# A change to a kernel

A Trainium2 kernel in raw Bass for eight cores. Each change is traced through the code before it is run; then its result is given, and at the end why.

## The inputs

From the reference program:

~~~python
D_MODEL = 2048
BATCH = 4
SEQ = 2048
DEPTH = 1
CHUNK = 64
HGRN_WIDTH = D_MODEL // 2
HGRN_HEAD_DIM = 128
HGRN_HEADS = HGRN_WIDTH // HGRN_HEAD_DIM
GMLP_WIDTH = D_MODEL // 2
GMLP_CHUNK = 128
GMLP_HEADS = 8
GMLP_HEAD_DIM = GMLP_WIDTH // GMLP_HEADS
D_FF = 4 * D_MODEL
PLE_DIM = 256
EPS = 1e-6
kernel_name = "hybrid_hgrn2_gmlp_gated_block"
def setup_inputs(seed: int = 0) -> dict:
    key = jax.random.key(seed)
    ks = jax.random.split(key, 24)
    f32 = jnp.float32
    n_in = 4 * HGRN_WIDTH + 2 * GMLP_WIDTH + 2 * D_MODEL
    def nrm(k, shape, fan_in):
        return jax.random.normal(k, shape, f32) * (fan_in ** -0.5)
    def gain(k, shape):
        return 1.0 + 0.02 * jax.random.normal(k, shape, f32)
    return {
        "x": jax.random.normal(ks[0], (BATCH, SEQ, D_MODEL), f32),
        "p": jax.random.normal(ks[1], (DEPTH, BATCH, SEQ, PLE_DIM), f32),
        "norm_mix": gain(ks[2], (DEPTH, D_MODEL)),
        "w_in": nrm(ks[3], (DEPTH, D_MODEL, n_in), D_MODEL),
        "lb_logits": 0.1 * jax.random.normal(ks[4], (DEPTH + 1, HGRN_WIDTH), f32),
        "hgrn_norm": gain(ks[5], (DEPTH, HGRN_HEAD_DIM)),
        "w_a_out": nrm(ks[6], (DEPTH, HGRN_WIDTH, D_MODEL), HGRN_WIDTH),
        "gmlp_ln_g": gain(ks[7], (DEPTH, GMLP_WIDTH)),
        "gmlp_ln_b": 0.02 * jax.random.normal(ks[8], (DEPTH, GMLP_WIDTH), f32),
        "w_spatial": nrm(ks[9], (DEPTH, GMLP_HEADS, GMLP_CHUNK, GMLP_CHUNK), GMLP_CHUNK),
        "b_spatial": gain(ks[10], (DEPTH, GMLP_HEADS, GMLP_CHUNK)),
        "w_b_out": nrm(ks[11], (DEPTH, GMLP_WIDTH, D_MODEL), GMLP_WIDTH),
        "w_o": nrm(ks[12], (DEPTH, D_MODEL, D_MODEL), D_MODEL),
        "norm_ffn": gain(ks[13], (DEPTH, D_MODEL)),
        "w_ff1": nrm(ks[14], (DEPTH, D_MODEL, D_FF), D_MODEL),
        "w_ff2": nrm(ks[15], (DEPTH, D_FF, D_MODEL), D_FF),
        "norm_ple": gain(ks[16], (DEPTH, D_MODEL)),
        "w_ple_gate": nrm(ks[17], (DEPTH, D_MODEL, D_MODEL), D_MODEL),
        "w_ple_proj": nrm(ks[18], (DEPTH, PLE_DIM, D_MODEL), PLE_DIM),
        "norm_final": gain(ks[19], (D_MODEL,)),
    }
~~~

## The kernel

This version passes the check below. Parts that the changes do not touch are left out, as marked.

~~~python
from contextlib import ExitStack
import numpy as np
import concourse.bass as bass
import concourse.mybir as mybir
from concourse.bass_utils import run_bass_kernel_spmd
F32 = mybir.dt.float32
BF16 = mybir.dt.bfloat16
AF = mybir.ActivationFunctionType
ALU = mybir.AluOpType
D = 2048
T = 1024
NH = 8
EPS = 1e-6
NSLOT = 4
BLK = 4096
C_GMIX, C_GFFN, C_GPLE, C_GFIN, C_L0, C_L1, C_HN, C_LNG, C_LNB, C_ID, C_MASK, NCV = 0, 16, 32, 48, 64, 72, 80, 81, 89, 97, 225, 353
def weight_blocks():
    blks = []
    for k in range(2):
        blks.append(("w_in", k * 1024, 1024, [(4096, 512)]))
    for j in range(2, 4):
        blks.append(("w_in", 0, D, [(4096 + j * 256, 256)]))
    for a in range(2):
        for k in range(2):
            blks.append(("w_in", k * 1024, 1024, [(2048 + a * 512, 512)]))
    for h in range(NH):
        blks.append(("w_in", 0, D, [(1024 + h * 128, 128), (h * 128, 128)]))
        blks.append(("w_in", 0, D, [(3072 + h * 128, 128)]))
    for a in range(2):
        for k in range(2):
            blks.append(("w_in", k * 1024, 1024, [(5120 + a * 512, 512)]))
    for n in range(16):
        blks.append(("w_in", 0, D, [(6144 + n * 128, 128), (8192 + n * 128, 128)]))
        blks.append(("w_ab", 0, 1024, [(n * 128, 128)]))
    for j in range(8):
        blks.append(("w_o", 0, D, [(j * 256, 256)]))
    for q in range(4):
        for j in range(8):
            blks.append(("w_ff1", 0, D, [(q * 2048 + j * 256, 256)]))
        for j in range(8):
            blks.append(("w_ff2", q * 2048, D, [(j * 256, 256)]))
    blks.append(("w_ple_proj", 0, 256, [(0, 2048)]))
    for j in range(8):
        blks.append(("w_ple_gate", 0, D, [(j * 256, 256)]))
    return blks
NBLK = 4 + 4 + 16 + 4 + 32 + 8 + 64 + 1 + 8
# ... lines 47 to 63 left out
LOADS = load_order()
LOAD_AT = {what: i for i, (what, blk, n) in enumerate(LOADS)}
def pack_weights(ws):
    blks = weight_blocks()
    out = np.zeros((len(blks), 128, BLK), np.float32)
    for i, (name, r0, K, cols) in enumerate(blks):
# ... lines 70 to 77 left out
        W = ws[name]
# ... lines 79 to 82 left out
class Signal:
    def __init__(self, nc, marks, name, step=1):
        self.sem = nc.alloc_semaphore(name=name)
        self.step, self.value = step, 0
        self.marks = marks.setdefault(name, {})
    def on(self, *event):
        self.value += self.step
        self.marks[event] = self.value
        return self.sem, self.step
    def also(self, *event):
        self.marks[event] = self.value
    def after(self, *event):
        return self.sem, self.marks.get(event, 1)
def mixer_order():
    out = [("V", 1, i) for i in range(8)] + [("V", 0, i) for i in range(8)] + [("V", 2, i) for i in range(8)]
    values = [(i + j, a) for i in (0, 4) for a in range(2) for j in range(4)]
    for X in range(10):
        a, b = X - 2, X - 1
        for k in range(8):
            if 0 <= a < NH:
                out += [[("attn", a, 0), ("spre", a)], [("attn", a, 1), ("kv", a, 0)],
                        [("kv", a, 1), ("intra", a, 0), ("intra", a, 1)], [("inter", a, 0), ("inter", a, 1), ("sqo", a)],
                        [("on", a)], [], [], []][k]
            if k == 4:
                if 0 <= b < NH:
                    out.append(("ek", b))
                if 0 <= a < NH:
                    out.append(("oln", a))
                if 0 <= b < NH:
                    out.append(("decay", b))
                if 0 <= a < NH:
                    out.append(("onorm", a))
                if X < NH:
                    out.append(("logf", X))
            if 0 <= b < NH:
                out += [[], [], [], [], [], [], [("tk", b)], [("tkp", b)]][k]
            if X < NH:
                out.append([("fp", X, 0), ("fp", X, 1), ("f", X, 0), ("f", X, 1), ("q", X, 0), ("q", X, 1), ("g", X, 0),
                            ("g", X, 1)][k])
                if X == 5 and k < 7:
                    out += [("V", 3, k)] if k < 6 else [("V", 3, 6), ("V", 3, 7)]
            else:
                g = 8 * (X - 8) + k
                out.append(("v", *values[g]))
                if g == 1:
                    out.append(("wmask", 0))
                if g in (2, 3):
                    out.append(("bt", g - 2))
                if g >= 2 and values[g - 2][1]:
                    out.append(("vn", values[g - 2][0]))
                if g and values[g - 1][1]:
                    out.append(("vst", values[g - 1][0]))
                out += [("sp", h, 0) for h in {10: (0,), 12: (1, 2), 13: (3, 4), 14: (5, 6), 15: (7,)}.get(g, ())]
    out += [("vn", 6), ("vst", 7)]
    out.append(("vn", 7))
    return out
def emit(marks):
    nc = bass.Bass("TRN2", target_bir_lowering=False)
    xT_d = nc.dram_tensor("xT", [D, T], F32, kind="ExternalInput").ap()
    xpT_d = nc.dram_tensor("xpT", [D, T], F32, kind="ExternalInput").ap()
    pT_d = nc.dram_tensor("pT", [256, T], F32, kind="ExternalInput").ap()
    wb_d = nc.dram_tensor("wb", [NBLK, 128, BLK], F32, kind="ExternalInput").ap()
    cv_d = nc.dram_tensor("cvec", [128, NCV], F32, kind="ExternalInput").ap()
    bsp_d = nc.dram_tensor("bsprow", [1, 1024], F32, kind="ExternalInput").ap()
    wsp_d = nc.dram_tensor("wspT", [128, 1024], F32, kind="ExternalInput").ap()
    grow_d = nc.dram_tensor("gainrow", [1, D], F32, kind="ExternalInput").ap()
    out_d = nc.dram_tensor("outT", [128, 16384], F32, kind="ExternalOutput").ap()
    es = ExitStack()
    RX = es.enter_context(nc.sbuf_tensor("RX", [128, 16384], F32))
    RH = es.enter_context(nc.sbuf_tensor("RH", [128, 16384], BF16))
    RP = es.enter_context(nc.sbuf_tensor("RP", [128, 16384], BF16))
    RQ = es.enter_context(nc.sbuf_tensor("RQ", [128, 16384], BF16))
    RW = es.enter_context(nc.sbuf_tensor("RW", [128, NSLOT * BLK], BF16))
    RC = es.enter_context(nc.sbuf_tensor("RC", [128, 3712], F32))
    PS = [es.enter_context(nc.psum_tensor(f"ps{i}", [128, 512], F32)) for i in range(8)]
    PE = Signal(nc, marks, "pe_done")
    ACT = Signal(nc, marks, "act_done")
    DVE = Signal(nc, marks, "dve_done")
    POOL = Signal(nc, marks, "pool_done")
    CVL = Signal(nc, marks, "cv_loaded", 16)
    WL = [Signal(nc, marks, f"w_loaded{s}", 16) for s in range(NSLOT)]
    UL = [Signal(nc, marks, f"u_loaded{p}", 16) for p in range(6)]
    U2L = [Signal(nc, marks, f"u2_loaded{p}", 16) for p in range(2)]
    XL = [Signal(nc, marks, f"x_loaded{i}", 16) for i in range(9)]
    XPL = [Signal(nc, marks, f"xp_loaded{i}", 16) for i in range(8)]
    BSPL = Signal(nc, marks, "bsp_loaded", 16)
    WSPL = Signal(nc, marks, "wsp_loaded", 16)
    PPL = Signal(nc, marks, "pp_loaded", 16)
    PGL = [Signal(nc, marks, f"pg_loaded{j}", 16) for j in range(4, 8)]
    XRL = [Signal(nc, marks, f"xr_loaded{i}", 16) for i in range(8)]
    GRL = Signal(nc, marks, "gain_row_loaded", 16)
    PTL = Signal(nc, marks, "pt_loaded", 16)
    OUTL = Signal(nc, marks, "out_stored", 16)
    block = es.enter_context(nc.Block())
    def c3(ap, t=1024):
        return ap.rearrange("p (c t) -> p c t", t=t)
    XT = c3(RX[:, :])
    HT = c3(RH[:, :])
    RPv = c3(RP[:, :])
    RQv = c3(RQ[:, :])
    WS = [RW[:, s * BLK:(s + 1) * BLK] for s in range(NSLOT)]
    CV = RC[:, 0:NCV]
    RSTD = RC[:, 360:1384]
    RSTDH = [RSTD[:, 0:512], RSTD[:, 512:1024]]
    SQ = [RC[:, 1384 + i * 256:1384 + (i + 1) * 256].bitcast(BF16) for i in range(2)]
    ACC = RC[:, 1896:2920]
    RSTDP = [RC[:, 1896:2408], RC[:, 3200:3712]]
    RSTDPT = RC[:, 3136:3144]
    RMASK = RC[:, 2408:2920].bitcast(BF16)
    ONESB = RC[:, 2920:2984].bitcast(BF16)
    IDB = RC[:, 2984:3048].bitcast(BF16)
    LB = RC[:, 3048:3056]
    OML = RC[:, 3056:3064]
    LBM1 = RC[:, 3064:3072]
    STATS = [RC[:, 3072 + i * 32:3072 + (i + 1) * 32] for i in range(2)]
    MISC = RC[:, 3192:3200]
    EPSC = MISC[:, 1:2]
    MHALF = MISC[:, 2:3]
    MASKF = CV[:, C_MASK:C_MASK + 128]
    def half(hf):
        return slice(hf * 512, (hf + 1) * 512)
    XPIECES = [(0, 1), (1, 2)] + [(c, c + 2) for c in range(2, 16, 2)]
    UPIECES = [0, 2, 4, 8, 12, 14]
    def piece_of(c):
        return next(i for i, (c0, c1) in enumerate(XPIECES) if c0 <= c < c1)
    def rxf(at, n=1024):
        return RX[:, at:at + n]
    def rxb(at, n=1024):
        return RX[:, at:at + n // 2].bitcast(BF16)
    VP = c3(rxb(0, 4096))
    SGP = [rxf(2048), rxf(3072)]
    BBP = rxf(4096)
    SGM = [rxf(5120), rxf(6144)]
    EK = rxf(7168)
    KHTP = rxb(8192)
    KPTOK = rxb(8704)
    KT = [rxb(9216), rxb(9728)]
    QT = [rxb(10240), rxb(10752)]
    ZG = [rxb(11264), rxb(11776)]
    KTOK = rxb(12288)
    ATS = rxb(12800)
    TB = [rxb(13312 + 64 * i, 128) for i in range(8)]
    UF = [rxf(13824 + 128 * i, 128) for i in range(3)]
    WD, BM, BL = rxf(14208, 8), rxf(14216, 8), rxf(14224, 1)
    BBM = rxf(14336)
    QQ = rxf(15360)
    VM = c3(RQ[:, 0:8192])
    OZ = c3(RQ[:, 0:8192])
    UU = c3(RQ[:, 8192:16384])
    UR = [RQ[:, i * 1024:(i + 1) * 1024].bitcast(F32) for i in range(8)]
    BT = ACC
    TMPS = [RP[:, i * 1024:(i + 1) * 1024].bitcast(F32) for i in range(2)]
    WSP = RP[:, 2048:3072]
    wsp3 = WSP.rearrange("p (h t) -> p h t", t=128)
    GVT = [RP[:, 4096 + i * 2048:4096 + (i + 1) * 2048].bitcast(F32) for i in range(2)] + [rxf(5120), rxf(2048)]
    VTG = c3(RP[:, 8192:16384])
    TMPA = [[RX[:, at + i * 512:at + (i + 1) * 512] for i in range(4)] for at in (14336, 7168)]
    PTB = c3(RP[:, 0:2048])
    WPP = RP[:, 4096:8192]
    wpp3 = c3(WPP, 2048)
    PG = [RP[:, 8192:12288], RP[:, 12288:16384], RQ[:, 0:4096], RQ[:, 4096:8192]]
    PARTS = [(0, 512), (512, 896)]
    ROWS = slice(896, 1024)
    COLS = [(0, 512), (512, 1024), (1024, 1536), (1536, 1792), (1792, 2048)]
    XR = RQ[:, 8192:12288].bitcast(F32)
    GROW = RQ[:, 12288:16384].bitcast(F32)
    SS = RC[:, 3136:3144]
    RT = SS[:, 7:8]
    RROW = MISC[:, 4:5]
    FINISH = {19 + k: [(c, 0) for c in range(k * 14 // 13, (k + 1) * 14 // 13)] for k in range(13)}
    FINISH_ROWS = [(0, 3), (3, 5), (5, 10), (10, 12), (12, 13), (13, 16)]
    GT = [RP[:, 2048 + i * 1024:2048 + (i + 1) * 1024].bitcast(F32) for i in range(2)]
    ORDER = mixer_order()
    LAST_TOTAL = {"xp": ("total", "x"), "wo": ("on", NH - 1), ("f2", 3): ("total", "wo")}
    UG = [(n, hf) for n in range(8) for hf in range(2)]
    U_TURN = [g for pair in zip(UG[8:], UG[4:8] + UG[:4]) for g in pair]
    def banks():
        out = {("u", n, hf): k if k < 8 else (k - 6) % 4 for k, (n, hf) in enumerate(UG)}
        p, small = 10, 0
        for st in ORDER:
            if st[0] in ("V", "fp", "f", "q", "g", "v", "bt"):
                out[st] = p % 4
                p += 1
            elif st[0] in ("tkp", "tk", "spre", "attn", "kv") or st[0] == "sp" and st[1] < 2:
                out[st] = 4 + small % 2
                small += 1
            elif st[0] == "sp":
                out[st] = 4 + st[1] % 4
            elif st[0] == "on":
                out[st] = 4 + small % 2
        return out
    BANK = banks()
    V_LOAD = [("V", 0), ("V", 1), ("V", 0), ("V", 2)]
    def frees(st):
        at = LOAD_AT
        if st[0] == "u" and st[1] < 4:
            return [at["u", 0], at["u", 1]] if st[1] == 3 and st[2] else []
        if st[0] == "u":
            return [at["u", st[1] // 2]] if st[1] % 2 and st[2] else []
        if st[0] == "V" and st[2] == 7 and st[1]:
            w = V_LOAD[st[1]]
            return [at[(*w, 0)], at[(*w, 1)]]
        if st[0] == "q" and st[2]:
            return [at["fq", st[1]]]
        if st[0] == "g" and st[2]:
            return [at["g", st[1]]]
        if st[0] == "v" and st[1] == 7:
            return [at["v", st[2], 0], at["v", st[2], 1]]
        return []
    def loaded(*what):
        j = LOAD_AT[what]
        return WL[j % NSLOT].after("w", j)
    def slot(*what):
        return WS[LOAD_AT[what] % NSLOT]
    def pe_program(e):
        freed = {}
        def take(bank):
            if bank in freed:
                sig, event = freed[bank]
                e.wait_ge(*sig.after(*event))
        def group(out, w3, cs, src, ts, kc=16):
            for c in range(kc):
                ins = e.matmul(out, w3[:, c, cs], src[:, c, ts], start=c == 0, stop=c == kc - 1)
            return ins
        def total(tag, at, halves=(0, 1)):
            for hf in halves:
                take(at + hf)
                e.wait_ge(*DVE.after("acc", tag, 15, hf))
                e.matmul(PS[at + hf][:, :], ONESB, SQ[hf], start=True, stop=True).then_inc(*PE.on("total", tag, hf))
                freed[at + hf] = (ACT, ("rstd_ln", tag, hf))
        e.wait_ge(*DVE.after("consts"))
        for c in range(16):
            e.wait_ge(*DVE.after("raw", c))
            if c in UPIECES:
                e.wait_ge(*UL[UPIECES.index(c)].after("w"))
            w3 = c3(slot("u", c // 8), 512)
            for n, hf in UG[:8]:
                ins = e.matmul(PS[BANK["u", n, hf]][:, :], w3[:, c % 8, n * 128:(n + 1) * 128], RPv[:, c, half(hf)],
                               start=c == 0, stop=c == 15)
                if c == 15:
                    ins.then_inc(*PE.on("u", n, hf))
                    freed[BANK["u", n, hf]] = (ACT, ("ur", n, hf))
                    for j in frees(("u", n, hf)):
                        PE.also("w_free", j)
        total("x", 0)
        for n, hf in UG[8:]:
            bank = BANK["u", n, hf]
            if (n, hf) == (6, 0):
                e.wait_ge(*loaded("u", 3))
            take(bank)
            w3 = c3(slot("u", n // 2), 256)
            for c in range(16):
                if (n, hf) == (4, 0) and c % 8 == 0:
                    e.wait_ge(*U2L[c // 8].after("w"))
                ins = e.matmul(PS[bank][:, :], w3[:, c, (n % 2) * 128:(n % 2 + 1) * 128], RPv[:, c, half(hf)],
                               start=c == 0, stop=c == 15)
            ins.then_inc(*PE.on("u", n, hf))
            freed[bank] = (ACT, ("u", n, hf))
            for j in frees(("u", n, hf)):
                PE.also("w_free", j)
        def spatial(h, g4, bank):
            take(bank)
            if h == 0:
                e.wait_ge(*DVE.after("vn", g4 * 4 + 3))
            for ii in range(4):
                i = g4 * 4 + ii
                ins = e.matmul(PS[bank][:, ii * 128:(ii + 1) * 128], VTG[:, i, h * 128:(h + 1) * 128], wsp3[:, h, :],
                               start=True, stop=True)
            ins.then_inc(*PE.on("sp", h, g4))
            freed[bank] = (DVE, ("spb", h, g4))
        for st in ORDER:
            kind, h = st[0], st[1]
            bank = BANK.get(st)
            if kind == "V":
# ... lines 357 to 365 left out
                if i == 0 and grp != 2:
                    for k in range(2):
                        e.wait_ge(*loaded(*V_LOAD[grp], k))
                src = HT if grp < 2 else RPv
                wide = [c3(slot(*V_LOAD[grp], k), 512) for k in range(2)]
                take(bank)
                for c in range(16):
                    if grp == 1 and i % 4 == 0:
                        e.wait_ge(*DVE.after("norm", c, i // 4))
                    if grp == 2 and i == 0:
                        e.wait_ge(*DVE.after("rawp", c))
# ... lines 377 to 469 left out
        def gate(n, hf, k):
            bank = ((2 * n + hf) % 2) * 4 + 2 * k
            take(bank)
            group(PS[bank][:, :], c3(slot("mg", n), 256), slice(k * 128, (k + 1) * 128), HT, half(hf)).then_inc(
                *PE.on("gb" if k else "ga", n, hf))
            freed[bank] = (ACT, ("sgb" if k else "sga", n, hf))
        def branch(n, hf, k):
            bank = ((2 * n + hf) % 2) * 4 + 2 * k + 1
            take(bank)
            w3 = c3(slot("mab", n)[:, k * 1024:(k + 1) * 1024], 128)
            group(PS[bank][:, :], w3, slice(0, 128), UU if k else OZ, half(hf), 8).then_inc(*PE.on("yb" if k else "ya", n, hf))
            freed[bank] = (DVE, ("mb" if k else "ma", n, hf))
# ... lines 482 to 518 left out
        def pair4():
            nonlocal turn
            turn += 1
            return ((turn - 1) % 3) * 2
# ... lines 523 to 547 left out
        def total_part(s, at):
            w = PARTS[s][1] - PARTS[s][0]
            take(at)
            e.wait_ge(*DVE.after("accp", 15, s))
            e.matmul(PS[at][:, 0:w], ONESB, SQ[s][:, 0:w], start=True, stop=True).then_inc(*PE.on("totalp", s))
            freed[at] = (ACT, ("rstdp_ln", s))
# ... lines 554 to 594 left out
        for a, (c0, c1) in enumerate(COLS):
# ... lines 596 to 613 left out
    def act_program(e):
        e.wait_ge(*DVE.after("lbd"))
        e.activation(out=LB, in_=LBM1, func=AF.Sigmoid).then_inc(*ACT.on("lb"))
        def square(tag, n, hf):
            if n:
                if n >= 2:
                    e.wait_ge(*DVE.after("acc", tag, n - 1, hf))
                elif tag in LAST_TOTAL:
                    e.wait_ge(*PE.after(*LAST_TOTAL[tag], hf))
            elif tag in LAST_TOTAL:
                e.wait_ge(*PE.after(*LAST_TOTAL[tag], hf))
            e.activation(out=SQ[hf] if n else ACC[:, half(hf)], in_=XT[:, n, half(hf)], func=AF.Square,
                         scale=D ** -0.5).then_inc(*ACT.on("sq", tag, n, hf))
        def rstd(tag, at, to, users=(), halves=(0, 1)):
            for hf in halves:
                e.wait_ge(*PE.after("total", tag, hf))
                if users:
                    e.wait_ge(*DVE.after(*users, hf))
                e.activation(out=to[hf], in_=PS[at + hf][:, :], func=AF.Ln, bias=EPSC).then_inc(*ACT.on("rstd_ln", tag, hf))
            for hf in halves:
                e.wait_ge(*ACT.after("rstd_ln", tag, hf))
                e.activation(out=to[hf], in_=to[hf], func=AF.Exp, scale=-0.5).then_inc(*ACT.on("rstd", tag, hf))
        for c in range(16):
            e.wait_ge(*XL[piece_of(c)].after("x"))
            for hf in range(2):
                square("x", c, hf)
        def raw_u(n, hf):
            e.wait_ge(*PE.after("u", n, hf))
            e.activation(out=UR[2 * n + hf], in_=PS[BANK["u", n, hf]][:, :], func=AF.Copy).then_inc(*ACT.on("ur", n, hf))
        for n, hf in UG[:4]:
            raw_u(n, hf)
        rstd("x", 0, RSTDH)
        for n, hf in UG[4:8]:
            raw_u(n, hf)
        for n, hf in U_TURN:
            e.wait_ge(*DVE.after("um", n, hf))
            e.activation(out=UU[:, n, half(hf)], in_=UR[2 * n + hf] if n < 4 else PS[BANK["u", n, hf]][:, :],
                         func=AF.Gelu).then_inc(*ACT.on("u", n, hf))
        for st in ORDER:
            kind, h = st[0], st[1]
            ps = PS[BANK[st]][:, :] if st in BANK else None
            if kind == "V":
                grp, i = st[1], st[2]
                to = (VM[:, 0:4, :], VM[:, 4:8, :], VP, VP)[grp][:, :, i * 128:(i + 1) * 128]
                if grp == 2 and i == 0:
                    rstd("xp", 6, RSTDP)
                    e.wait_ge(*PE.after("totalt"))
                    e.activation(out=RSTDPT, in_=PS[4][:, 0:8], func=AF.Ln, bias=EPSC).then_inc(*ACT.on("rstdt_ln"))
                    e.wait_ge(*ACT.after("rstdt_ln"))
                    e.activation(out=RSTDPT, in_=RSTDPT, func=AF.Exp, scale=-0.5).then_inc(*ACT.on("rstdt"))
                    e.wait_ge(*ACT.after("rstdt"))
                    e.wait_ge(*DVE.after("rawp", 15))
                if grp == 3 and i == 0:
                    e.wait_ge(*PE.after("spre", 3))
                e.wait_ge(*PE.after(*st))
                e.activation(out=to, in_=ps.rearrange("p (h d) -> p h d", d=128), func=AF.Copy,
                             scale=RSTDPT[:, i:i + 1] if grp >= 2 else 1.0).then_inc(*ACT.on(*st))
                if grp == 0:
                    e.wait_ge(*XPL[i].after("x"))
                    for c in (2 * i, 2 * i + 1):
                        for hf in range(2):
# ... lines 675 to 773 left out
        def after_add(tag, gcol):
            for n in range(16):
                for hf in range(2):
                    e.wait_ge(*DVE.after("xadd", tag, n, hf))
                    square(tag, n, hf)
                    e.activation(out=HT[:, n, half(hf)], in_=XT[:, n, half(hf)], func=AF.Copy,
                                 scale=CV[:, gcol + n:gcol + n + 1]).then_inc(*ACT.on("ht", tag, n, hf))
# ... lines 781 to 802 left out
        def square_part(n, s):
            t0, t1 = PARTS[s]
            e.wait_ge(*DVE.after("xadd", "pg", n, s))
            e.wait_ge(*(DVE.after("accp", n - 1, s) if n >= 2 else PE.after("total", ("f2", 3), s)))
            if n == 1 and s == 1:
                e.wait_ge(*PE.after("rt"))
            e.activation(out=SQ[s][:, 0:t1 - t0] if n else ACC[:, 512 * s:512 * s + t1 - t0], in_=XT[:, n, t0:t1],
                         func=AF.Square, scale=D ** -0.5).then_inc(*ACT.on("sqp", n, s))
        def rstd_part(s):
            t0, t1 = PARTS[s]
            e.wait_ge(*PE.after("totalp", s))
            e.wait_ge(*DVE.after("gt1", 15, s))
            e.activation(out=RSTD[:, t0:t1], in_=PS[6 + s][:, 0:t1 - t0], func=AF.Ln, bias=EPSC).then_inc(*ACT.on("rstdp_ln", s))
            e.wait_ge(*ACT.after("rstdp_ln", s))
            e.activation(out=RSTD[:, t0:t1], in_=RSTD[:, t0:t1], func=AF.Exp, scale=-0.5).then_inc(*ACT.on("rstdp", s))
# ... lines 818 to 829 left out
        def ln_table(k):
            e.activation(out=MISC[:, 3:4], in_=EPSC, func=AF.Ln).then_inc(*ACT.on("ln_table", k))
        def row_sigmoid(a):
            c0, c1 = COLS[a]
            e.wait_ge(*PE.after("rpg", a))
            if a < 2:
                e.wait_ge(*DVE.after("xadd", "pg", 14 + a, 1))
            else:
                e.wait_ge(*(POOL if a < 5 else DVE).after("radd", a - 2))
            e.activation(out=GT[a % 2][:, 0:c1 - c0], in_=PS[((16 * 9 + 32 + a) % 3) * 2][:, 0:c1 - c0], func=AF.Sigmoid,
                         scale=RT).then_inc(*ACT.on("rsig", a))
        def row_square(a):
            c0, c1 = COLS[a]
            e.wait_ge(*(POOL if a < 3 else DVE).after("radd", a))
            col = a + 1 if a < 4 else 6
            if a >= 2:
                e.wait_ge(*ACT.after("rsq", a - 2))
            e.activation(out=SQ[a % 2][:, 0:c1 - c0], in_=XR[:, c0:c1], func=AF.Square, scale=D ** -0.5,
                         accum_out=SS[:, col:col + 1]).then_inc(*ACT.on("rsq", a))
# ... lines 849 to 868 left out
        for c0, c1, a in ((512, 1024, 1), (1024, 1280, 2)):
            e.wait_ge(*POOL.after("rgain", a))
            e.activation(out=XR[:, c0:c1], in_=XR[:, c0:c1], func=AF.Copy, scale=RROW).then_inc(*ACT.on("rfin", c1))
    def project_bank(k):
        return lambda n: ((16 * k + n) % 3) * 2
    def dve_program(e):
        e.memset(EPSC, EPS).then_inc(*DVE.on("epsc"))
        e.memset(MHALF, -0.5).then_inc(*DVE.on("mhalf"))
        e.memset(ONESB, 1.0).then_inc(*DVE.on("ones"))
# ... lines 878 to 880 left out
        e.wait_ge(*ACT.after("lb"))
        e.tensor_scalar(out=OML, in0=LB, scalar1=-1.0, scalar2=1.0, op0=ALU.mult, op1=ALU.add).then_inc(*DVE.on("oml"))
        e.tensor_scalar(out=LBM1, in0=LB, scalar1=-1.0, scalar2=None, op0=ALU.add).then_inc(*DVE.on("lbm1"))
        def accumulate(tag, n, hf):
            acc = ACC[:, half(hf)]
            e.wait_ge(*ACT.after("sq", tag, n, hf))
            if n >= 2:
                e.wait_ge(*DVE.after("acc", tag, n - 1, hf))
            e.tensor_tensor(out=SQ[hf] if n == 15 else acc, in0=acc, in1=SQ[hf], op=ALU.add).then_inc(
                *DVE.on("acc", tag, n, hf))
        def rstd(tag):
            for hf in range(2):
                e.wait_ge(*ACT.after("rstd", tag, hf))
        for c in range(16):
            e.wait_ge(*XL[piece_of(c)].after("x"))
            e.tensor_scalar(out=RPv[:, c, :], in0=XT[:, c, :], scalar1=CV[:, C_GMIX + c:C_GMIX + c + 1], scalar2=None,
                            op0=ALU.mult).then_inc(*DVE.on("raw", c))
            for hf in range(2):
                if c >= 2:
                    accumulate("x", c - 1, hf)
        for hf in range(2):
            accumulate("x", 15, hf)
        def normalise(dst, tag, c, hf):
            e.scalar_tensor_tensor(out=dst[:, c, half(hf)], in0=XT[:, c, half(hf)], scalar=CV[:, C_GMIX + c:C_GMIX + c + 1],
                                   in1=RSTD[:, half(hf)], op0=ALU.mult, op1=ALU.mult).then_inc(*DVE.on(tag, c, hf))
        def u_scale(n, hf):
            if n < 4:
                at = UR[2 * n + hf]
                e.wait_ge(*ACT.after("ur", n, hf))
            else:
                at = PS[BANK["u", n, hf]][:, :]
                e.wait_ge(*PE.after("u", n, hf))
            e.tensor_tensor(out=at, in0=at, in1=RSTD[:, half(hf)], op=ALU.mult).then_inc(*DVE.on("um", n, hf))
        rstd("x")
        for hf in range(2):
            for c in range(16):
                normalise(HT, "norm", c, hf)
                if hf == 0:
                    u_scale(*U_TURN[c])
        e.wait_ge(*PE.after("u", 7, 1))
        for c in range(16):
            e.wait_ge(*XPL[c // 2].after("x"))
            e.tensor_scalar(out=RPv[:, c, :], in0=XT[:, c, :], scalar1=CV[:, C_GMIX + c:C_GMIX + c + 1], scalar2=None,
# ... lines 924 to 927 left out
        for c in (14, 15):
            for hf in range(2):
                accumulate("xp", c, hf)
        e.wait_ge(*DVE.after("acc", "xp", 15, 1))
        e.memset(RMASK, 1.0).then_inc(*DVE.on("rmask1"))
        e.wait_ge(*DVE.after("rmask1"))
        e.memset(RMASK[:, 0::128], 0.0).then_inc(*DVE.on("rmask"))
        e.wait_ge(*DVE.after("rawp", 15))
        for hf in range(2):
# ... lines 937 to 942 left out
        def lower(p0, t0):
            m = MASKF[p0:p0 + 64, t0:128]
            return bass.AP(m.tensor, m.offset, [[m.ap[0][0], 64], [0, 4], [1, 128 - t0]])
        def spatial(h, g4, bank):
            tmp = TMPS[h % 2]
            bt = BT[:, h * 128:h * 128 + 1]
            bt_bc = bass.AP(bt.tensor, bt.offset, [[bt.ap[0][0], 128], [0, 4], [1, 128]])
            e.wait_ge(*PE.after("sp", h, g4))
            if (h, g4) == (0, 0):
                e.wait_ge(*DVE.after("bt", 1))
            if h + g4 >= 2:
                e.wait_ge(*DVE.after("spm", (h - 2) % 8, g4 if h >= 2 else 0))
            e.scalar_tensor_tensor(out=tmp.rearrange("p (i t) -> p i t", t=128),
                                   in0=PS[bank][:, :].rearrange("p (i t) -> p i t", t=128),
                                   scalar=CV[:, C_LNG + h:C_LNG + h + 1], in1=bt_bc, op0=ALU.mult, op1=ALU.add).then_inc(
                                       *DVE.on("spb", h, g4))
            e.wait_ge(*DVE.after("spb", h, g4))
            e.wait_ge(*ACT.after("u", h, g4))
            e.tensor_tensor(out=UU[:, h, half(g4)], in0=UU[:, h, half(g4)], in1=tmp, op=ALU.mult).then_inc(*DVE.on("spm", h, g4))
        for st in ORDER:
# ... lines 963 to 1079 left out
        def merge(n, hf):
            g = (2 * n + hf) % 2
            b0 = g * 4
            ta, tb = TMPA[n == 1][2 * g], TMPA[n == 1][2 * g + 1]
            e.wait_ge(*ACT.after("sga", n, hf))
            e.wait_ge(*PE.after("ya", n, hf))
            e.tensor_tensor(out=ta, in0=ta, in1=PS[b0 + 1][:, :], op=ALU.mult).then_inc(*DVE.on("ma", n, hf))
            e.wait_ge(*ACT.after("sgb", n, hf))
            e.wait_ge(*PE.after("yb", n, hf))
            e.tensor_tensor(out=tb, in0=tb, in1=PS[b0 + 3][:, :], op=ALU.mult).then_inc(*DVE.on("mb", n, hf))
            e.wait_ge(*DVE.after("mb", n, hf))
            e.tensor_tensor(out=RPv[:, n, half(hf)], in0=ta, in1=tb, op=ALU.add).then_inc(*DVE.on("m", n, hf))
# ... lines 1092 to 1113 left out
        before = "wo"
# ... lines 1115 to 1127 left out
        def finish(c, s):
            t0, t1 = PARTS[s]
            if c == 0:
                e.wait_ge(*ACT.after("rstdp", s))
            e.scalar_tensor_tensor(out=XT[:, c, t0:t1], in0=XT[:, c, t0:t1], scalar=CV[:, C_GFIN + c:C_GFIN + c + 1],
                                   in1=RSTD[:, t0:t1], op0=ALU.mult, op1=ALU.mult).then_inc(*DVE.on("fin", c, s))
        def accumulate_part(n, s):
            w = PARTS[s][1] - PARTS[s][0]
            acc = ACC[:, 512 * s:512 * s + w]
            e.wait_ge(*ACT.after("sqp", n, s))
            if n >= 2:
                e.wait_ge(*DVE.after("accp", n - 1, s))
            e.tensor_tensor(out=SQ[s][:, 0:w] if n == 15 else acc, in0=acc, in1=SQ[s][:, 0:w], op=ALU.add).then_inc(
                *DVE.on("accp", n, s))
        rstd(("f2", 3))
        for t in range(32):
# ... lines 1144 to 1167 left out
            e.wait_ge(*ACT.after("ht", ("f2", 3), n, s))
            e.tensor_tensor(out=XT[:, n, t0:t1], in0=XT[:, n, t0:t1], in1=gt, op=ALU.add).then_inc(*DVE.on("xadd", "pg", n, s))
        accumulate_part(15, 1)
        for c in (14, 15):
            finish(c, 0)
        for a, (c0, c1) in enumerate(COLS):
# ... lines 1174 to 1178 left out
            e.wait_ge(*PE.after("rpp", a))
            e.tensor_tensor(out=gt, in0=gt, in1=PS[((16 * 9 + 32 + a) % 3) * 2 + 1][:, 0:c1 - c0], op=ALU.mult).then_inc(
                *DVE.on("rgt", a))
            if a >= 3:
# ... lines 1183 to 1185 left out
                e.wait_ge(*ACT.after("xr", 3))
                e.tensor_tensor(out=XR[:, c0:c1], in0=XR[:, c0:c1], in1=gt, op=ALU.add).then_inc(*DVE.on("radd", a))
        e.wait_ge(*ACT.after("rsq", 3))
        e.tensor_reduce(out=SS[:, 5:6], in_=SS[:, 0:5], axis=mybir.AxisListType.X, op=ALU.add).then_inc(*DVE.on("rbias"))
        for c in range(*FINISH_ROWS[5]):
            finish(c, 1)
        e.wait_ge(*ACT.after("rrow"))
        for c0, c1, a in ((0, 512, 0), (1280, 1792, 3)):
            e.wait_ge(*POOL.after("rgain", a))
            e.tensor_scalar(out=XR[:, c0:c1], in0=XR[:, c0:c1], scalar1=RROW, scalar2=None, op0=ALU.mult).then_inc(
                *DVE.on("rfin", c1))
        e.scalar_tensor_tensor(out=XR[:, 1792:2048], in0=XR[:, 1792:2048], scalar=RROW, in1=GROW[:, 1792:2048], op0=ALU.mult,
                               op1=ALU.mult).then_inc(*DVE.on("rfin", 2048))
    def pool_program(e):
        def load(j):
            if j >= NSLOT:
                e.wait_ge(*PE.after("w_free", j - NSLOT))
            what, blk, n = LOADS[j]
            e.dma_start(out=c3(WS[j % NSLOT][:, 0:n], 2048), in_=c3(wb_d[blk][:, 0:n], 2048)).then_inc(*WL[j % NSLOT].on("w", j))
        for p, (c, behind) in enumerate(zip(UPIECES, (None, None, 0, 2, 6, 8))):
            c1 = (UPIECES + [16])[p + 1]
            cols = slice(c % 8 * 512, (c1 - 1) % 8 * 512 + 512)
            if behind is not None:
                e.wait_ge(*XL[piece_of(behind)].after("x"))
            e.dma_start(out=WS[c // 8][:, cols], in_=wb_d[c // 8][:, cols]).then_inc(*UL[p].on("w"))
        e.wait_ge(*XL[piece_of(13)].after("x"))
        for p in range(2):
            cols = slice(p * 2048, (p + 1) * 2048)
            e.dma_start(out=WS[2][:, cols], in_=wb_d[2][:, cols]).then_inc(*U2L[p].on("w"))
        load(3)
        for j in range(4, 8):
            load(j)
        nxt = 8
        for st in ORDER:
# ... lines 1220 to 1232 left out
            if kind == "vst":
                sv = STATS[h % 2]
                e.wait_ge(*DVE.after("vstat", h))
                e.tensor_tensor(out=sv[:, 18:19], in0=sv[:, 17:18], in1=EPSC, op=ALU.add).then_inc(*POOL.on("veps", h))
                e.wait_ge(*POOL.after("veps", h))
                e.tensor_tensor(out=sv[:, 18:19], in0=sv[:, 18:19], in1=MHALF, op=ALU.pow).then_inc(*POOL.on("vrs", h))
# ... lines 1239 to 1241 left out
        for j in range(nxt, len(LOADS)):
# ... lines 1243 to 1246 left out
            if j == LOAD_AT["f2", 3, 2]:
                e.dma_start(out=c3(WPP, 2048), in_=c3(wb_d[132], 2048)).then_inc(*PPL.on("w"))
            if j in (LOAD_AT["f2", 3, 4], LOAD_AT["f2", 3, 6]):
                k = (j - LOAD_AT["f2", 3, 4]) // 2
                e.dma_start(out=c3(PG[k], 2048), in_=c3(wb_d[137 + k], 2048)).then_inc(*PGL[k].on("w"))
        e.wait_ge(*PE.after(("f2", 3), 15, 1))
        for k in (2, 3):
            e.dma_start(out=c3(PG[k], 2048), in_=c3(wb_d[137 + k], 2048)).then_inc(*PGL[k].on("w"))
        e.wait_ge(*DVE.after("rteps"))
        e.tensor_tensor(out=RT, in0=RT, in1=MHALF, op=ALU.pow).then_inc(*POOL.on("rt"))
        def row_gain(a):
            c0, c1 = COLS[a]
            e.wait_ge(*ACT.after("rsq", a))
            e.tensor_tensor(out=XR[:, c0:c1], in0=XR[:, c0:c1], in1=GROW[:, c0:c1], op=ALU.mult).then_inc(*POOL.on("rgain", a))
        e.wait_ge(*GRL.after("row"))
        e.wait_ge(*ACT.after("xr", 3))
        for a in range(3):
            c0, c1 = COLS[a]
            e.wait_ge(*DVE.after("rgt", a))
            e.tensor_tensor(out=XR[:, c0:c1], in0=XR[:, c0:c1], in1=GT[a % 2][:, 0:c1 - c0], op=ALU.add).then_inc(
                *POOL.on("radd", a))
            if a:
# ... lines 1269 to 1271 left out
    def sp_program(e):
# ... lines 1273 to 1275 left out
        for i, (c0, c1) in enumerate(XPIECES):
            if i == 1:
                e.wait_ge(*XL[0].after("x"))
            e.dma_start(out=XT[:, c0:c1, :], in_=xv[:, c0:c1, :]).then_inc(*XL[i].on("x"))
        for i in range(8):
            e.wait_ge(*DVE.after("norm", 2 * i + 1, 1))
            e.dma_start(out=XT[:, 2 * i:2 * i + 2, :], in_=xpv[:, 2 * i:2 * i + 2, :]).then_inc(*XPL[i].on("x"))
        e.wait_ge(*DVE.after("scanm", 7))
# ... lines 1284 to 1287 left out
        e.wait_ge(*PE.after(("f2", 3), 15, 1))
        e.dma_start(out=GROW, in_=bass.AP(grow_d.tensor, 0, [[0, 128], [1, D]])).then_inc(*GRL.on("row"))
        for s in range(2):
            t0, t1 = PARTS[s]
# ... lines 1292 to 1310 left out
def build_program():
    marks = {}
    emit(marks)
    return emit(marks)
# ... lines 1315 to 1344 left out
    for core in range(8):
        b, half = core // 2, core % 2
# ... lines 1347 to 1354 left out
def unpack_out(o):
    rows = []
    for t0, t1 in ((0, 512), (512, 896)):
        rows.append(o[:, 16 * t0:16 * t1].reshape(128, 16, t1 - t0).transpose(2, 1, 0).reshape(t1 - t0, D))
    rows.append(o[:, 14336:16384])
    return np.concatenate(rows, axis=0)
_NC_CACHE = {}
def kernel(**inputs):
    maps = make_in_maps(inputs)
    if "nc" not in _NC_CACHE:
        _NC_CACHE["nc"] = build_program()
    res = run_bass_kernel_spmd(_NC_CACHE["nc"], maps, core_ids=list(range(8)))
    out = np.empty((4, 2 * T, D), np.float32)
    for core in range(8):
        b, half = core // 2, core % 2
        out[b, half * T:(half + 1) * T, :] = unpack_out(np.asarray(res.results[core]["outT"]))
    return out
~~~

## The check

Each version is built for the chip and then run in the instruction-level simulator with its race detector on. The run must end, and the outputs must be finite and agree with the reference within bounds. A version can fail by a data race, a semaphore race, a deadlock, NaN or inf, wrong values, a read of memory that it has not written, or a refusal by the build. The simulator fills memory that was never written with NaN and refuses most reads of bytes that still belong to an earlier tile. The race detector takes semaphore waits and drains, with what follows from them, as order. Queue order serves between TensorE's matmuls and transposes, except in the row-tile case below; on another engine it does not order a compute instruction's write after an earlier compute instruction's read, whatever the distance. It also counts as data races, when nothing orders them, two engines on one PSUM bank and 32-partition quadrant, reads included; two matmuls from different row tiles of one tiling mode into one bank and quadrant; and two Pool instructions in which different Q7 cores both read or both write the same 16 partitions, the cores being counted from each operand's start partition. A wait on an engine's compute instruction covers its earlier compute instructions. Most reads of SBUF or PSUM bytes last written under another tensor's name are refused, padding included.

## Change 1, to the kernel above

~~~diff
--- before.py
+++ after.py
@@ -16,10 +16,8 @@
 C_GMIX, C_GFFN, C_GPLE, C_GFIN, C_L0, C_L1, C_HN, C_LNG, C_LNB, C_ID, C_MASK, NCV = 0, 16, 32, 48, 64, 72, 80, 81, 89, 97, 225, 353
 def weight_blocks():
     blks = []
-    for k in range(2):
-        blks.append(("w_in", k * 1024, 1024, [(4096, 512)]))
-    for j in range(2, 4):
-        blks.append(("w_in", 0, D, [(4096 + j * 256, 256)]))
+    for k, a in ((0, 0), (0, 1), (1, 1), (1, 0)):
+        blks.append(("w_in", k * 1024, 1024, [(4096 + a * 512, 512)]))
     for a in range(2):
         for k in range(2):
             blks.append(("w_in", k * 1024, 1024, [(2048 + a * 512, 512)]))
@@ -161,8 +159,7 @@
     POOL = Signal(nc, marks, "pool_done")
     CVL = Signal(nc, marks, "cv_loaded", 16)
     WL = [Signal(nc, marks, f"w_loaded{s}", 16) for s in range(NSLOT)]
-    UL = [Signal(nc, marks, f"u_loaded{p}", 16) for p in range(6)]
-    U2L = [Signal(nc, marks, f"u2_loaded{p}", 16) for p in range(2)]
+    UL = [Signal(nc, marks, f"u_loaded{p}", 16) for p in range(9)]
     XL = [Signal(nc, marks, f"x_loaded{i}", 16) for i in range(9)]
     XPL = [Signal(nc, marks, f"xp_loaded{i}", 16) for i in range(8)]
     BSPL = Signal(nc, marks, "bsp_loaded", 16)
@@ -202,7 +199,9 @@
     def half(hf):
         return slice(hf * 512, (hf + 1) * 512)
     XPIECES = [(0, 1), (1, 2)] + [(c, c + 2) for c in range(2, 16, 2)]
-    UPIECES = [0, 2, 4, 8, 12, 14]
+    UPIECES = [(0, 0, 2, None), (0, 2, 4, None), (0, 4, 8, 0), (1, 0, 4, 4), (1, 4, 8, 6), (2, 0, 4, 8), (2, 4, 8, 10),
+               (3, 0, 4, 12), (3, 4, 8, 14)]
+    UFIRST = {(j, c0): p for p, (j, c0, c1, x) in enumerate(UPIECES)}
     def piece_of(c):
         return next(i for i, (c0, c1) in enumerate(XPIECES) if c0 <= c < c1)
     def rxf(at, n=1024):
@@ -255,9 +254,10 @@
     ORDER = mixer_order()
     LAST_TOTAL = {"xp": ("total", "x"), "wo": ("on", NH - 1), ("f2", 3): ("total", "wo")}
     UG = [(n, hf) for n in range(8) for hf in range(2)]
-    U_TURN = [g for pair in zip(UG[8:], UG[4:8] + UG[:4]) for g in pair]
+    U_A, U_B = UG[:8], UG[8:]
+    UPART = [UU[:, row, :].bitcast(F32) for row in (0, 4, 1, 5, 2, 6, 3, 7)]
     def banks():
-        out = {("u", n, hf): k if k < 8 else (k - 6) % 4 for k, (n, hf) in enumerate(UG)}
+        out = {("u", n, hf): (2, 3, 0, 1, 4, 5, 6, 7)[k] if k < 8 else k - 8 for k, (n, hf) in enumerate(UG)}
         p, small = 10, 0
         for st in ORDER:
             if st[0] in ("V", "fp", "f", "q", "g", "v", "bt"):
@@ -275,10 +275,6 @@
     V_LOAD = [("V", 0), ("V", 1), ("V", 0), ("V", 2)]
     def frees(st):
         at = LOAD_AT
-        if st[0] == "u" and st[1] < 4:
-            return [at["u", 0], at["u", 1]] if st[1] == 3 and st[2] else []
-        if st[0] == "u":
-            return [at["u", st[1] // 2]] if st[1] % 2 and st[2] else []
         if st[0] == "V" and st[2] == 7 and st[1]:
             w = V_LOAD[st[1]]
             return [at[(*w, 0)], at[(*w, 1)]]
@@ -311,35 +307,53 @@
                 e.matmul(PS[at + hf][:, :], ONESB, SQ[hf], start=True, stop=True).then_inc(*PE.on("total", tag, hf))
                 freed[at + hf] = (ACT, ("rstd_ln", tag, hf))
         e.wait_ge(*DVE.after("consts"))
-        for c in range(16):
+        def u_product(g, bank, j, c, start, stop):
+            w3 = c3(slot("u", j), 512)
+            n, hf = UG[g]
+            return e.matmul(PS[bank][:, :], w3[:, c % 8, (n % 4) * 128:(n % 4 + 1) * 128], RPv[:, c, half(hf)], start=start,
+                            stop=stop)
+        for c in range(8):
             e.wait_ge(*DVE.after("raw", c))
-            if c in UPIECES:
-                e.wait_ge(*UL[UPIECES.index(c)].after("w"))
-            w3 = c3(slot("u", c // 8), 512)
-            for n, hf in UG[:8]:
-                ins = e.matmul(PS[BANK["u", n, hf]][:, :], w3[:, c % 8, n * 128:(n + 1) * 128], RPv[:, c, half(hf)],
-                               start=c == 0, stop=c == 15)
+            if (0, c) in UFIRST:
+                e.wait_ge(*UL[UFIRST[0, c]].after("w"))
+            if c < 6:
+                for g in range(8):
+                    u_product(g, g, 0, c, c == 0, False)
+        for g in range(8):
+            for c in (6, 7):
+                ins = u_product(g, g, 0, c, False, c == 7)
+            ins.then_inc(*PE.on("up", *UG[g]))
+            freed[g] = (ACT, ("up", *UG[g]))
+        PE.also("w_free", LOAD_AT["u", 0])
+        for c0 in (0, 4):
+            e.wait_ge(*UL[UFIRST[1, c0]].after("w"))
+            for g in range(8, 16):
+                if c0 == 0:
+                    take(g - 8)
+                for c in range(c0, c0 + 4):
+                    ins = u_product(g, g - 8, 1, c, c == 0, False)
+        ins.then_inc(*PE.on("w_free", LOAD_AT["u", 1]))
+        for c in range(8, 16):
+            e.wait_ge(*DVE.after("raw", c))
+            if (2, c - 8) in UFIRST:
+                e.wait_ge(*UL[UFIRST[2, c - 8]].after("w"))
+            for g in range(8, 16):
+                ins = u_product(g, g - 8, 2, c, False, c == 15)
                 if c == 15:
-                    ins.then_inc(*PE.on("u", n, hf))
-                    freed[BANK["u", n, hf]] = (ACT, ("ur", n, hf))
-                    for j in frees(("u", n, hf)):
-                        PE.also("w_free", j)
+                    ins.then_inc(*PE.on("u", *UG[g]))
+                    freed[g - 8] = (ACT if g < 12 else DVE, ("ur", *UG[g]))
+        PE.also("w_free", LOAD_AT["u", 2])
         total("x", 0)
-        for n, hf in UG[8:]:
-            bank = BANK["u", n, hf]
-            if (n, hf) == (6, 0):
-                e.wait_ge(*loaded("u", 3))
+        for g in range(8):
+            bank = BANK[("u", *UG[g])]
             take(bank)
-            w3 = c3(slot("u", n // 2), 256)
-            for c in range(16):
-                if (n, hf) == (4, 0) and c % 8 == 0:
-                    e.wait_ge(*U2L[c // 8].after("w"))
-                ins = e.matmul(PS[bank][:, :], w3[:, c, (n % 2) * 128:(n % 2 + 1) * 128], RPv[:, c, half(hf)],
-                               start=c == 0, stop=c == 15)
-            ins.then_inc(*PE.on("u", n, hf))
-            freed[bank] = (ACT, ("u", n, hf))
-            for j in frees(("u", n, hf)):
-                PE.also("w_free", j)
+            for c in range(8, 16):
+                if g == 0 and (3, c - 8) in UFIRST:
+                    e.wait_ge(*UL[UFIRST[3, c - 8]].after("w"))
+                ins = u_product(g, bank, 3, c, c == 8, c == 15)
+            ins.then_inc(*PE.on("u", *UG[g]))
+            freed[bank] = (ACT, ("u", *UG[g]))
+        PE.also("w_free", LOAD_AT["u", 3])
         def spatial(h, g4, bank):
             take(bank)
             if h == 0:
@@ -637,18 +651,22 @@
             e.wait_ge(*XL[piece_of(c)].after("x"))
             for hf in range(2):
                 square("x", c, hf)
-        def raw_u(n, hf):
+            if c == 7:
+                for g, (n, hf) in enumerate(U_A):
+                    e.wait_ge(*PE.after("up", n, hf))
+                    e.activation(out=UPART[g], in_=PS[g][:, :], func=AF.Copy).then_inc(*ACT.on("up", n, hf))
+        e.activation(out=MISC[:, 3:4], in_=EPSC, func=AF.Ln).then_inc(*ACT.on("ln_table_x"))
+        for g, (n, hf) in enumerate(U_B[:4]):
             e.wait_ge(*PE.after("u", n, hf))
-            e.activation(out=UR[2 * n + hf], in_=PS[BANK["u", n, hf]][:, :], func=AF.Copy).then_inc(*ACT.on("ur", n, hf))
-        for n, hf in UG[:4]:
-            raw_u(n, hf)
+            e.activation(out=UR[g], in_=PS[g][:, :], func=AF.Copy).then_inc(*ACT.on("ur", n, hf))
         rstd("x", 0, RSTDH)
-        for n, hf in UG[4:8]:
-            raw_u(n, hf)
-        for n, hf in U_TURN:
-            e.wait_ge(*DVE.after("um", n, hf))
-            e.activation(out=UU[:, n, half(hf)], in_=UR[2 * n + hf] if n < 4 else PS[BANK["u", n, hf]][:, :],
-                         func=AF.Gelu).then_inc(*ACT.on("u", n, hf))
+        def gelu(groups):
+            for n, hf in groups:
+                e.wait_ge(*DVE.after("um", n, hf))
+                e.activation(out=UU[:, n, half(hf)], in_=PS[BANK["u", n, hf]][:, :] if n < 4 else UR[2 * n + hf - 8],
+                             func=AF.Gelu).then_inc(*ACT.on("u", n, hf))
+        gelu(U_A[:4])
+        GELU_AT = {("V", 1, 3): U_A[4:], ("V", 1, 4): U_B[:4], ("V", 1, 5): U_B[4:]}
         for st in ORDER:
             kind, h = st[0], st[1]
             ps = PS[BANK[st]][:, :] if st in BANK else None
@@ -668,6 +686,7 @@
                 e.wait_ge(*PE.after(*st))
                 e.activation(out=to, in_=ps.rearrange("p (h d) -> p h d", d=128), func=AF.Copy,
                              scale=RSTDPT[:, i:i + 1] if grp >= 2 else 1.0).then_inc(*ACT.on(*st))
+                gelu(GELU_AT.get(st, ()))
                 if grp == 0:
                     e.wait_ge(*XPL[i].after("x"))
                     for c in (2 * i, 2 * i + 1):
@@ -905,19 +924,28 @@
                                    in1=RSTD[:, half(hf)], op0=ALU.mult, op1=ALU.mult).then_inc(*DVE.on(tag, c, hf))
         def u_scale(n, hf):
             if n < 4:
-                at = UR[2 * n + hf]
-                e.wait_ge(*ACT.after("ur", n, hf))
-            else:
                 at = PS[BANK["u", n, hf]][:, :]
                 e.wait_ge(*PE.after("u", n, hf))
+                e.wait_ge(*ACT.after("up", n, hf))
+                e.tensor_tensor(out=at, in0=at, in1=UPART[2 * n + hf], op=ALU.add).then_inc(*DVE.on("ua", n, hf))
+                e.wait_ge(*DVE.after("ua", n, hf))
+            else:
+                at = UR[2 * n + hf - 8]
+                e.wait_ge(*(ACT if n < 6 else DVE).after("ur", n, hf))
             e.tensor_tensor(out=at, in0=at, in1=RSTD[:, half(hf)], op=ALU.mult).then_inc(*DVE.on("um", n, hf))
+        for g, (n, hf) in enumerate(U_B[4:]):
+            e.wait_ge(*PE.after("u", n, hf))
+            e.tensor_copy(out=UR[4 + g], in_=PS[4 + g][:, :]).then_inc(*DVE.on("ur", n, hf))
         rstd("x")
-        for hf in range(2):
-            for c in range(16):
-                normalise(HT, "norm", c, hf)
-                if hf == 0:
-                    u_scale(*U_TURN[c])
-        e.wait_ge(*PE.after("u", 7, 1))
+        for c in range(16):
+            normalise(HT, "norm", c, 0)
+            if c in (6, 9, 12, 15):
+                u_scale(*U_A[(c - 6) // 3])
+        for c in range(16):
+            normalise(HT, "norm", c, 1)
+        for n, hf in U_A[4:] + U_B:
+            u_scale(n, hf)
+        e.wait_ge(*PE.after("u", 3, 1))
         for c in range(16):
             e.wait_ge(*XPL[c // 2].after("x"))
             e.tensor_scalar(out=RPv[:, c, :], in0=XT[:, c, :], scalar1=CV[:, C_GMIX + c:C_GMIX + c + 1], scalar2=None,
@@ -1202,17 +1230,10 @@
                 e.wait_ge(*PE.after("w_free", j - NSLOT))
             what, blk, n = LOADS[j]
             e.dma_start(out=c3(WS[j % NSLOT][:, 0:n], 2048), in_=c3(wb_d[blk][:, 0:n], 2048)).then_inc(*WL[j % NSLOT].on("w", j))
-        for p, (c, behind) in enumerate(zip(UPIECES, (None, None, 0, 2, 6, 8))):
-            c1 = (UPIECES + [16])[p + 1]
-            cols = slice(c % 8 * 512, (c1 - 1) % 8 * 512 + 512)
+        for p, (j, c0, c1, behind) in enumerate(UPIECES):
             if behind is not None:
                 e.wait_ge(*XL[piece_of(behind)].after("x"))
-            e.dma_start(out=WS[c // 8][:, cols], in_=wb_d[c // 8][:, cols]).then_inc(*UL[p].on("w"))
-        e.wait_ge(*XL[piece_of(13)].after("x"))
-        for p in range(2):
-            cols = slice(p * 2048, (p + 1) * 2048)
-            e.dma_start(out=WS[2][:, cols], in_=wb_d[2][:, cols]).then_inc(*U2L[p].on("w"))
-        load(3)
+            e.dma_start(out=WS[j][:, c0 * 512:c1 * 512], in_=wb_d[j][:, c0 * 512:c1 * 512]).then_inc(*UL[p].on("w"))
         for j in range(4, 8):
             load(j)
         nxt = 8
@@ -1276,6 +1297,8 @@
         for i, (c0, c1) in enumerate(XPIECES):
             if i == 1:
                 e.wait_ge(*XL[0].after("x"))
+            if c0 == 8:
+                e.wait_ge(*XL[piece_of(6)].after("x"))
             e.dma_start(out=XT[:, c0:c1, :], in_=xv[:, c0:c1, :]).then_inc(*XL[i].on("x"))
         for i in range(8):
             e.wait_ge(*DVE.after("norm", 2 * i + 1, 1))
~~~

### Trace

1. The diff, in order.
- `weight_blocks`: w_in blocks 0..3 become (k,a) = (0,0),(0,1),(1,1),(1,0), each 1024 rows by 512 columns.
- Signals: `UL` goes from 6 to 9, `U2L` goes.
- `UPIECES` become nine (slot, c0, c1, behind) tuples, with the `UFIRST` lookup.
- `U_TURN` goes. `U_A`, `U_B` and `UPART` (UU rows as fp32) come. Banks for u become 2,3,0,1,4..7 for n<4 and 0..7 for n>=4.
- `frees`: the u cases go.
- PE: u products in four phases over slots 0..3, banks 0..7.
- ACT: "up" copies after square 7, a Ln into MISC[:,3:4], `ur` copies of U_B[:4], and gelus moved partly into the V loop.
- DVE: `ua` add, `tensor_copy` into UR[4..7], four `u_scale` calls among the hf=0 norms, `u_scale` of the rest after the hf=1 norms.
- Pool: nine piece loads; `load(3)` goes.
- SP: a wait before the x piece starting at 8.

2. Do weights and products match? Phase 1 uses j=0 (k0,a0) with g 0..7, n 0..3. Phase 2 uses j=1 (k0,a1) with g 8..15, `(n % 4)*128`. Phase 3 uses j=2 (k1,a1) for c 8..15, g 8..15. Phase 4 uses j=3 (k1,a0) for c 8..15, g 0..7. All four agree with the new blocks. Slot numbers come from `load_order`, which is left out; u 0..3 in slots 0..3 matches the piece writes to `WS[j]`.

3. Pieces: (0,0,2),(0,2,4),(0,4,8) are awaited at c=0, 2 and 4. Slot 1 is awaited at c0 = 0 and 4, slot 2 at c=8 and 12, and slot 3 at c=8 and 12 when g==0. All nine are waited for before their first matmul.

4. Start flags and banks. Phase 1, g=0: c=0 has start True, c=7 has stop True and increments `up`. Phase 2 takes bank g-8, freed by ACT `up`, and starts at c=0. Phase 3 continues to c=15. Nothing else enters those banks between the two phases, so the accumulation is intact. `total("x", 0)` takes banks 0 and 1 after ACT `ur` (4,0),(4,1). Phase 4 visits 2,3 (ACT `ur` (5,0),(5,1)), 0,1 (ACT `rstd_ln`), then 4..7 (DVE `ur`). Each wait names the last reader.

5. Can this ring of waits stop? ACT, after square 7, waits for PE `up`, which needs raw 7. DVE reaches raw 7 and then acc 6, needing only square 6, already issued by ACT. PE phase 2 needs the `up` copies, and these need nothing from phase 2. Phase 4 bank 4 needs the DVE copy of `ur` (6,0), issued before DVE waits on `rstd("x")`. `u_scale` (0,0) after norm 6 waits PE u (0,0), which needs no norm. SP's wait on the piece of 6 is an earlier load. No cycle appears in the printed lines.

6. Operands of the new ops. `ua` reads one PSUM tensor and one SBUF tensor (UPART) and writes fp32 to PSUM: legal, since a VectorE instruction may take one tensor input from PSUM. The Trainium skill's PSUM page allows 4-byte writes there. The `tensor_copy` into UR is fp32 from PSUM: legal. The Ln reads EPSC, set by DVE before `lbd`, which ACT awaited.

7. Does a gelu overwrite an unread UPART row? UPART[0..7] are UU rows 0,4,1,5,2,6,3,7. Gelu (0,0) and (0,1) write row 0, read by `ua` (0,0). Gelu (1,0) writes row 1, which is UPART[2], read by `ua` (1,0), awaited through `um` (1,0). Rows 2 and 3 hold UPART[4] and UPART[6], read by `ua` (2,0) and (3,0), before `um` (2,0) and (3,0). Rows 4..7 are written only by U_B gelus, whose `um` follow every `ua` on DVE. These closures hold through `e.wait_ge(*DVE.after("um", n, hf))`.

8. UR rows. UR[i] is `RQ[:, i * 1024:(i + 1) * 1024]`, and `VM = c3(RQ[:, 0:8192])`, so UR[i] is exactly VM row i. The new copies put U_B[:4] in UR[0..3] and U_B[4:], that is (6,0),(6,1),(7,0),(7,1), in UR[4..7]. What else writes those bytes before their last read?

9. The V loop. `mixer_order` begins with ("V",1,0)..("V",1,7). ACT's destination for grp 1 is `VM[:, 4:8, :]` with columns `i * 128:(i + 1) * 128`. So ("V",1,0) writes bf16 columns 0..127 of rows 4..7, the first 64 fp32 of each of UR[4..7]. ("V",1,1) to ("V",1,5) write the next five stretches, through column 767. Formerly all sixteen gelus stood before the loop, so no UR row was live here.

10. When is UR[4..7] last read now? `GELU_AT` places U_B[4:] under ("V",1,5), and `gelu(GELU_AT.get(st, ()))` runs after the V activation of that step. So ACT itself overwrites six of eight 128-column stretches of UR[4..7] before its gelu of (6,0) reads them. UR[0..3] is safe: its gelus come at ("V",1,4), and rows 0..3 are written only by group 0, later.

11. Is the DVE side ordered with those writes? `um` (6,0) reads and writes UR[4], and comes after all norms of hf=1 and after U_A[4:], U_B[:4]. ACT ("V",1,0) waits `PE.after("V", 1, 0)`. PE's printed waits there are loads, `take(2)` = ACT u (0,0), and `norm` c, 0 for i < 4. ACT's own earlier gelus reach `um` (1,1), issued right after norm (15,0). None reaches `um` (6,0).

12. In the other direction, does `um` (6,0) wait for the V write? It waits `DVE.after("ur", 6, 0)`. Earlier DVE waits, among them `rstd` "x", PE u, ACT `up` and ACT `ur`, are all for work before ("V",1,0) on ACT. So ACT's write to UR[4] columns 0..127 and DVE's in-place multiply are ordered by nothing printed. PE lines 357 to 365 are left out, and a wait on `um` there cannot be excluded. Even so, step 10 would leave wrong gelu inputs.

13. The rest: `e.wait_ge(*PE.after("u", 3, 1))` before rawp covers PE's last RPv reads of the u phases, as phase 4 ends with (3,1). x reloads still wait `norm` (2i+1, 1). V banks 2,3,0,1 take ACT u (0,0),(0,1),(1,0),(1,1), all issued before ("V",1,0). These close.

14. Ranking. The overlap of VM rows 4..7 with UR[4..7] is certain. ACT ("V",1,0) against DVE `um` (6,0) should be reported first, as a race on SBUF, and the same overlap would give wrong u values for n = 6 and 7 if the race were passed over. The forecast is a data race, with wrong values as the second possibility.

Verdict before the run: it fails with a data race (chance of passing: 3 in 100).

### Result

The version failed with a data race.

~~~text
RaceCondition: Single-core race (core 0)
READ(RQ) without proper synchronization with prior op WRITE(RQ) which is Activation instruction #55, but this READ is only synchronized with Activation instructions through #50.
Prior Instruction I-11044 : ACT Activation out=[dt.bfloat16@RQ_set+4096:[[16384, 128], [1024, 4], [1, 128]]] in=[dt.float32@ps2_set:[[512, 128], [1, 512]], 0, 1, 0] func=ActivationFunctionType.Copy  update:S[act_done]++1
Current Instruction I-13136 : DVE TensorTensor out=[dt.float32@RQ_set+2048:[[8192, 128], [1, 512]]] in=[dt.float32@RQ_set+2048:[[8192, 128], [1, 512]], dt.float32@RC_set+360:[[3712, 128], [1, 512]]] op=AluOpType.mult  update:S[dve_done]++1
~~~

## Trying a fix

Steps 9 to 12 found this. Activation #55 is ("V", 1, 0), writing VM rows 4..7 from RQ+4096; I-13136 is `um` (6,0), in place on UR[4] at fp32 offset 2048. The DVE's knowledge stops at #50, `rstd` ("x", 1). Step 10's UR[0..3] needs a wait too.

~~~diff
--- before.py
+++ after.py
@@ -257,4 +257,5 @@
     U_A, U_B = UG[:8], UG[8:]
     UPART = [UU[:, row, :].bitcast(F32) for row in (0, 4, 1, 5, 2, 6, 3, 7)]
+    URB = UR[:4] + [ACC[:, 0:512], ACC[:, 512:1024], RC[:, 1384:1896], RSTDP[1]]
     def banks():
         out = {("u", n, hf): (2, 3, 0, 1, 4, 5, 6, 7)[k] if k < 8 else k - 8 for k, (n, hf) in enumerate(UG)}
@@ -664,5 +665,5 @@
             for n, hf in groups:
                 e.wait_ge(*DVE.after("um", n, hf))
-                e.activation(out=UU[:, n, half(hf)], in_=PS[BANK["u", n, hf]][:, :] if n < 4 else UR[2 * n + hf - 8],
+                e.activation(out=UU[:, n, half(hf)], in_=PS[BANK["u", n, hf]][:, :] if n < 4 else URB[2 * n + hf - 8],
                              func=AF.Gelu).then_inc(*ACT.on("u", n, hf))
         gelu(U_A[:4])
@@ -674,4 +675,6 @@
                 grp, i = st[1], st[2]
                 to = (VM[:, 0:4, :], VM[:, 4:8, :], VP, VP)[grp][:, :, i * 128:(i + 1) * 128]
+                if grp == 0 and i == 0:
+                    e.wait_ge(*ACT.after("u", 7, 1))
                 if grp == 2 and i == 0:
                     rstd("xp", 6, RSTDP)
@@ -931,10 +934,11 @@
                 e.wait_ge(*DVE.after("ua", n, hf))
             else:
-                at = UR[2 * n + hf - 8]
+                at = URB[2 * n + hf - 8]
                 e.wait_ge(*(ACT if n < 6 else DVE).after("ur", n, hf))
             e.tensor_tensor(out=at, in0=at, in1=RSTD[:, half(hf)], op=ALU.mult).then_inc(*DVE.on("um", n, hf))
+        e.wait_ge(*PE.after("total", "x", 1))
         for g, (n, hf) in enumerate(U_B[4:]):
             e.wait_ge(*PE.after("u", n, hf))
-            e.tensor_copy(out=UR[4 + g], in_=PS[4 + g][:, :]).then_inc(*DVE.on("ur", n, hf))
+            e.tensor_copy(out=URB[4 + g], in_=PS[4 + g][:, :]).then_inc(*DVE.on("ur", n, hf))
         rstd("x")
         for c in range(16):
~~~

The four late copies leave VM for ACC, the SQ pair and RSTDP[1], which printed code leaves idle from `total` ("x", 1) to the first "xp" square. The DVE wait covers their earlier readers. The ACT wait on `u` (7,1) orders the gelus before V group 0 and those squares. No wait cycle appears. A left-out line that uses this RC space, or another hidden race, is the remaining risk, and a moderate one. Chance of passing: 84 in 100.

The patched version passed the check.

The run confirms the relocated buffers and both waits together; no hunk was tested alone, and the patched version was not run on a chip. It cures the fault and keeps the late gelus. All four DVE copies now follow `total` ("x", 1), though only those into `ACC` and the `SQ` bytes need its order. The forecast's reading that the new `RC` space is idle rested partly on left-out lines.

## Why change 1 failed

The rule comes from the check: only semaphore waits and drains, with what follows from them, order two engines, and on ACT queue order does not put a write after an earlier read.

Before the change all sixteen gelus stood before the V loop. The gelus that read `UR[4..7]` through `U_TURN` came ahead of that of (6,0). Bank 2, which ("V",1,0) takes, was freed by ACT `u` (6,0), so ACT's wait on that product covered those reads. The gelus of `UR[0..3]` were covered for group 0 in the same way, through bank 2 and ("V",1,4). Moving the gelus behind ("V",1,4) and ("V",1,5) took both protections away.

A chip would be harmed: ACT's own program order overwrites six of the eight stretches before gelu (6,0) reads them, whatever the timing.

The trace in hindsight. Steps 8 to 12 decided it, with the right pair. Step 10 is false where it says "UR[0..3] is safe": gelus of `U_B[:4]` read those rows after ("V",1,4) on ACT, and ("V",0,0) writes them. Its PE product takes bank 18 % 4 = 2, freed by ("V",1,4), which does not cover the gelus. By the check's rule, queue order on ACT does not order a write after an earlier read. No printed wait closes it, though some PE lines are left out and no run tested it alone; the patched version waits for ACT `u` (7,1) before group 0.

Step 12 left unseen PE lines open; the message, with DVE covered only through #50, settles that no ordering reached `um` (6,0). Step 2 rested on the left-out `load_order`. The wrong values of step 14 were never shown by a run, since the race was reported first.

To carry over. When a change delays the last read of a scratch buffer, list every view of those bytes and check that waits, directly or through other engines, put each later writer after that read, including a writer on the reader's own engine.
